# A change to a kernel

A Trainium2 kernel in Tile. Each change is traced through the code before it is run; then its result is given, and at the end why.

## The inputs

From the reference program:

~~~python
D_MODEL = 1024
BATCH = 1
SEQ = 512
DEPTH = 2
Q_BLOCK = 128
LN_EPS = 1e-5
RMS_EPS = 1e-5
N_BUCKETS = 32
MAX_DISTANCE = 2048
N_BIAS_COLS = 16
A_HEADS = 4
A_QK = 64
A_V = 128
B_PAIRS = ((128, 1), (512, 4), (2048, 16))
B_HEADS = 4
B_DIM = 64
C_HEADS = 8
C_KV_GROUPS = 2
C_DIM = 64
CMP_LEN = 32
CMP_STRIDE = 16
CMP_HIDDEN = 256
SLC_BLOCK = 64
SLC_TOP_N = 16
SLC_Q_CHUNK = 32
WIN_SIZE = 512
D_HEADS = 8
D_Q_LORA = 384
D_KV_LORA = 256
D_NOPE = 64
D_ROPE = 32
D_V = 64
ROPE_THETA = 10000.0
D_FF = 2816
CONV_W = 3
EVEN_SPLITS = (2 * A_HEADS * A_QK, 2 * A_HEADS * A_QK, A_HEADS * A_V, len(B_PAIRS) * 3 * B_HEADS * B_DIM)
EVEN_IN = sum(EVEN_SPLITS)
EVEN_OUT = A_HEADS * A_V + B_HEADS * B_DIM
ODD_SPLITS = (C_HEADS * C_DIM, 3 * 2 * C_KV_GROUPS * C_DIM, 3 * C_HEADS, D_Q_LORA, D_KV_LORA, D_ROPE)
ODD_IN = sum(ODD_SPLITS)
ODD_OUT = C_HEADS * C_DIM + D_HEADS * D_V
N_MIXERS = 2
N_LRU = (DEPTH + 1) // 2
N_RET = DEPTH // 2
D_RNN = 3 * D_MODEL // 2
CONV_W_2 = 4
def setup_inputs(seed=0):
    out = dict(first_inputs(seed))
    for name, value in second_inputs(seed + 1).items():
        if name != "x":
            out[name + "_2"] = value
    return out
def setup_inputs(seed=0):
    import zlib
    import numpy as np
    out = dict(_drawn_inputs(seed))
    spreads = {}
    factors = {'ev_lambda': 6.4,
     'ev_subln': 3.508,
     'od_q_norm': 8.0,
     'od_kv_norm': 8.0,
     'ffn_conv_b': 5.13,
     'lru_b_a_2': 8.0,
     'lru_b_x_2': 7.3,
     'od_cmp_pe': 5.679}
    for name, (base, spread) in spreads.items():
        noise = np.random.default_rng([zlib.crc32(name.encode()), seed]).standard_normal(out[name].shape)
        drawn = base * np.exp(spread * noise) if base else spread * noise
        out[name] = jnp.asarray(drawn.astype(out[name].dtype))
    for name, factor in factors.items():
        out[name] = (out[name] * factor).astype(out[name].dtype)
    return out
~~~

## The kernel

This version passes the check below. Parts that the changes do not touch are left out, as marked.

~~~python
import math
from collections import deque
from contextlib import ExitStack
import numpy as np
import concourse.bass as bass
import concourse.tile as tile
from concourse import mybir
from concourse.masks import make_identity
F32 = mybir.dt.float32
F32R = mybir.dt.float32r
AF = mybir.ActivationFunctionType
ALU = mybir.AluOpType
AX = mybir.AxisListType
ADD, SUB, MUL, MAX, MIN = ALU.add, ALU.subtract, ALU.mult, ALU.max, ALU.min
# ... lines 15 to 17 left out
BIG = 3.0e38
# ... lines 19 to 29 left out
def run(gen):
    for _ in gen:
# ... lines 32 to 62 left out
def start(gen, n):
    for _ in range(n):
        yield next(gen)
def pipeline(steps, stages, ready=None):
    depth = max(k for _, k in stages)
# ... lines 68 to 81 left out
class Core:
# ... lines 83 to 85 left out
    def __init__(self, ctx, tc, io):
        self.tc, self.nc, self.io = tc, tc.nc, io
        nc = tc.nc
        self.V, self.A, self.G, self.T = nc.vector, nc.scalar, nc.gpsimd, nc.tensor
# ... lines 90 to 116 left out
    def fr(self, *tiles):
        for t in tiles:
            kind, k, _ = self.where.pop(id(t))
            self.free[kind].append(k)
# ... lines 121 to 124 left out
    def ps(self, kind="mm"):
        q = self.kinds[kind]
        b = q[0]
        q.rotate(-1)
        return self.pp.tile([128, 512], F32, tag=f"bank{b}", name=self.name("p"))
    def unit(self, srcs, zero=0):
        self.units.append({"srcs": srcs, "left": 0, "tile": None, "zero": zero})
        return len(self.units) - 1
    def piece(self, u, view, a, b, direct=False):
        self.units[u]["left"] += 1
        self.plist.append((u, view, a, b, direct))
    def pump(self, split=True):
        while True:
# ... lines 138 to 151 left out
            if split and n < len(self.plist) and self.room():
                u, view, a, b, direct = self.plist[n]
                raw = self.units[u]["tile"]
                if raw is not None:
                    src = view(raw)
                    if direct:
                        self.live.append((u, src, None))
                    else:
                        self.live.append((None,) + self.split_piece(src, a, b))
# ... lines 161 to 169 left out
    def split_piece(self, src, a, b):
# ... lines 171 to 175 left out
        else:
# ... lines 177 to 179 left out
            for c in (0, m):
                s = self.al(F32R), self.al(F32R)
                slots.append(s)
                hi, lo = (t[:, :m * b].rearrange("p (a b) -> p a b", a=m) for t in s)
                parts.append((hi, lo, src[:, c:c + m]))
# ... lines 185 to 203 left out
    def get(self, n=1):
        for _ in range(self.held):
# ... lines 206 to 217 left out
    def mm3(self, out, lhs, rhs, start, stop):
        (lh, ll), (rh, rl) = lhs, rhs
        mm = self.T.matmul
        mm(out, lh, rh, start=start, stop=False)
        mm(out, lh, rl, start=False, stop=False)
        mm(out, ll, rh, start=False, stop=stop)
    step = 8
    def fm(self, ps, piece, kc=8, t0=0, t1=S):
        wh, wl = piece
        for k in range(kc):
            self.mm3(ps[:, t0:t1], (wh[:, k], wl[:, k]), (self.xh[:, k, t0:t1], self.xl[:, k, t0:t1]),
# ... lines 229 to 231 left out
    def fms(self, evacs, split=0):
        n = 0
        if split:
            self.flush(1)
            self.extra, self.eager = 0, False
            ws = self.get(split)
            pss = [self.ps() for _ in ws]
            for t0 in (0, 256):
                for k, (w, p) in enumerate(zip(ws, pss)):
# ... lines 241 to 254 left out
    def tm(self, lhs, kpers, n, done, tail=3, pack=False, kind="mm", before=None, extra=2, middle=None):
        if pack:
            two = [self.ps(kind), self.ps(kind)]
            pss = [two[i // 2][:, (i % 2) * 256:(i % 2) * 256 + n] for i in range(4)]
        else:
            two = [self.ps(kind) for _ in range(4)]
            pss = [p[:, :n] for p in two]
        K = sum(kpers)
        k0 = 0
        for j in range(len(kpers) - tail):
            (wh, wl), = self.get()
            for k in range(kpers[j]):
                if before:
                    before(k0 + k)
                for i in range(4):
                    self.mm3(pss[i], lhs(k0 + k, i), (wh[:, k], wl[:, k]), k0 + k == 0 and not (pack and i % 2),
# ... lines 271 to 273 left out
        if tail:
            self.extra = extra
            ws = self.get(tail)
            for i in range(4):
                k = k0
                for j, (wh, wl) in enumerate(ws):
                    if middle and i == 3 and j == MID[tail]:
                        middle()
                    for q in range(kpers[len(kpers) - tail + j]):
                        self.mm3(pss[i], lhs(k, i), (wh[:, q], wl[:, q]), k == 0, k == K - 1)
                        k += 1
                done(i, pss[i])
                yield (k - k0) * 3 * 216 * n // 512
        else:
            for i in range(4):
                if not pack:
                    done(i, pss[i])
# ... lines 291 to 293 left out
    def two_scores(self, outs, q, tiles, k, widths):
        for j, (a, b) in enumerate(((0, 0), (0, 1), (1, 0))):
            for e in range(2):
                r = slice(64 * e, 64 * e + 64)
                i, n = tiles[e], widths[e]
                self.T.matmul(outs[e][:, :n], q[a][r, i * 128:i * 128 + 128], k[b][r, :n], start=j == 0, stop=j == 2)
    def split(self, hi, lo, src, scale=None):
        if scale is None:
            self.A.copy(hi, src)
            self.V.tensor_tensor(lo, src, hi, op=SUB)
        else:
            self.A.activation(hi, src, AF.Copy if isinstance(scale, float) else AF.Identity, scale=scale)
            self.V.scalar_tensor_tensor(lo, src, scale, hi, op0=MUL, op1=SUB)
# ... lines 307 to 312 left out
    def to_xt(self, i, halves):
        for b in range(2):
            p = self.ps()
            for c in range(4):
                self.T.transpose(p[:, c * 128:(c + 1) * 128], halves[b][:, c * 128:(c + 1) * 128], self.ident)
            pv = p.rearrange("p (c t) -> p c t", c=4)
            t = slice(i * 128, (i + 1) * 128)
            self.split(self.xh[:, 4 * b:4 * b + 4, t], self.xl[:, 4 * b:4 * b + 4, t], pv)
    def rstd(self, out, var, scale, eps):
        self.A.activation(out, var, AF.Sqrt, bias=self.eps[eps], scale=scale)
        self.V.reciprocal(out, out)
    def residual(self, i, half, ps, alpha=ALPHA):
# ... lines 325 to 329 left out
    def layer_norm(self, i, gb, st):
# ... lines 331 to 337 left out
        self.A.activation(rs, mv[:, 1:2], AF.Sqrt, bias=self.eps[1e-5], scale=1.0)
# ... lines 339 to 341 left out
        self.A.activation(b, b, AF.Identity, scale=rs, bias=nb)
# ... lines 343 to 352 left out
    def rms_pre(self, i, g):
# ... lines 354 to 356 left out
        xs = self.xhalves(i)
        for b in range(2):
            self.A.activation(h[b], xs[b], AF.Square, accum_out=ss[:, b:b + 1])
        yield
        self.V.tensor_tensor(rs, ss[:, 0:1], ss[:, 1:2], op=ADD)
        self.A.activation(rs, rs, AF.Sqrt, bias=self.eps[1e-6], scale=1.0 / D)
        yield
        self.V.reciprocal(rs, rs)
        self.A.activation(h[1], xs[1], AF.Copy, scale=rs)
        self.G.tensor_tensor(h[1], h[1], g[:, 512:], op=MUL)
        self.V.scalar_tensor_tensor(h[0], xs[0], rs, g[:, :512], op0=MUL, op1=MUL)
# ... lines 368 to 370 left out
        self.pending.append((i, later))
# ... lines 372 to 375 left out
    def tail(self, i, norm, late):
        if i == 0:
            self.norms = []
        self.norms.append(norm)
# ... lines 380 to 391 left out
    def setup(self):
# ... lines 393 to 409 left out
        self.onehot = [self.al() for _ in range(3)]
# ... lines 411 to 414 left out
    def biases(self):
        nc = self.nc
        flat = self.dp.tile([16, 1536], F32, name="flat")
        for c, oh in enumerate(self.onehot):
            p = self.ps()
            self.T.matmul(p[:16], self.tbl, oh[:33], start=True, stop=True)
# ... lines 421 to 435 left out
    def param_rows(self):
# ... lines 437 to 447 left out
        for l in range(2):
# ... lines 449 to 451 left out
            ends.append(n)
# ... lines 453 to 456 left out
        ends.append(n)
# ... lines 458 to 462 left out
        ends.append(n)
        self.row_ends = ends
    def params(self):
# ... lines 466 to 468 left out
        for s, e in enumerate(ends):
            self.T.transpose(p[:, s * 128:s * 128 + e], rv[:e, s], self.ident[:e, :e])
        for s, e in enumerate(ends):
            self.V.tensor_copy(self.par[:, s, :e], p[:, s * 128:s * 128 + e])
        self.fr(rows)
    def mixer0_weights(self):
# ... lines 475 to 483 left out
        def qk(hp):
            us = []
            for base in (0, 512):
                us.append(self.unit([(lambda r, m=m: r.rearrange("p (k m n) -> p k m n", k=8, m=2)[:, :, m],
# ... lines 488 to 522 left out
    def mixer0(self):
        io, A, V, G, T = self.io, self.A, self.V, self.G, self.T
# ... lines 525 to 537 left out
        va = [self.ps("v") for _ in range(4)]
# ... lines 539 to 541 left out
        def values(*pairs):
            for j, i in pairs:
                wh, wl = self.live[j][1:]
                c = slice(i * 128, i * 128 + 128)
                for q in range(2):
                    k = 2 * j + q
                    self.mm3(va[i], (self.xh[:, k, c], self.xl[:, k, c]), (wh[:, q], wl[:, q]), k == 0, k == 7)
# ... lines 549 to 580 left out
        for j in range(2):
            V.tensor_tensor_reduce(out=lp[:, 256:320], in0=lp[:, 128 * j:128 * j + 64], in1=lp[:, 128 * j + 64:128 * j + 128],
                                   scale=1.0, scalar=0.0, op0=MUL, op1=ADD, accum_out=le[:, j:j + 1])
# ... lines 584 to 610 left out
        def dB(st):
# ... lines 612 to 615 left out
            for m in range(2):
                x = al()
                V.tensor_tensor_reduce(out=x[:, :nk], in0=st["s"][m][:, :nk], in1=strips[h][:, 384 - 128 * i:384 - 128 * i + nk],
                                       scale=-1.0, scalar=BIG, op0=ADD, op1=MIN, accum_out=nm[:, m:m + 1])
                A.activation(x[:, :nk], x[:, :nk], AF.Exp, scale=-1.0, bias=nm[:, m:m + 1], accum_out=st["den"][:, m:m + 1])
                st["p"].append(x)
# ... lines 622 to 631 left out
        def dT(st):
            p = st["t"] = self.ps("t")
            for k in range(st["i"] + 1):
                T.transpose(p[:, k * 128:k * 128 + 128], st["p"][0][:, k * 128:k * 128 + 128], self.ident)
# ... lines 636 to 640 left out
        def dD(st):
# ... lines 642 to 645 left out
            for k in range(i + 1):
                T.matmul(o[:, i * 128:i * 128 + 128], st["pt"][:, k * 128:k * 128 + 128], va[k][:, h * 128:h * 128 + 128],
# ... lines 648 to 662 left out
        def diff_end():
# ... lines 664 to 670 left out
            for h in range(4):
                p = self.ps("t")
                for j in range(4):
                    T.transpose(p[:, j * 128:j * 128 + 128], oa[h][:, j * 128:j * 128 + 128], self.ident)
# ... lines 675 to 677 left out
                A.activation(hi, p, AF.Copy, scale=g08)
# ... lines 679 to 703 left out
        def hq_evac(p, hc, ps):
            d = PD[p]
            z = Z[p, hc] = al()
            A.activation(z.rearrange("p (r j) -> p r j", r=d), perm(ps, d), AF.Copy, scale=0.125)
# ... lines 708 to 723 left out
        def scores(hc):
            pair_strips(hc)
            a, b = pst[hc]
            for p in range(3):
# ... lines 728 to 730 left out
                x = [(al(), al()) if p == 0 else al() for _ in range(2)]
                rows = slice(0, 64), slice(64, 128)
                if p == 0:
                    for i in range(4):
                        ps = [self.ps("s") for _ in range(2)]
                        k0, n = max(i - 1, 0) * 128, 256 if i else 128
                        for hd, r in enumerate(rows):
                            T.matmul(ps[hd][:, :n], z[r, i * 128:i * 128 + 128], kb[r, k0:k0 + n], start=True, stop=True)
                        for hd in range(2):
                            t, c = ((1, 256), (0, 0), (0, 256), (1, 0))[i]
                            V.tensor_tensor_reduce(out=x[hd][t][:, c:c + n], in0=ps[hd][:, :n],
                                                   in1=a[:, hd * 256 + 256 - n:hd * 256 + 256],
                                                   scale=1.0, scalar=-BIG, op0=ADD, op1=MAX,
                                                   accum_out=mst[:, 0, i, 2 * hc + hd:2 * hc + hd + 1])
                        yield 800
                else:
                    ps = [self.ps("s") for _ in range(2)]
                    for i in range(4):
                        c = slice(i * 128, i * 128 + 128)
                        for hd, r in enumerate(rows):
                            T.matmul(ps[hd][:, c], z[r, c], kb[r, c], start=True, stop=True)
# ... lines 752 to 766 left out
        def blocks(h):
            x0, x1 = SS[0, h]
            out = []
            for i in range(4):
                t, c = ((x1, 256), (x0, 0), (x0, 256), (x1, 0))[i]
                if i:
                    out.append((0, t, c, i - 1, i))
                    c += 128
                out.append((0, t, c, i, i))
            for p in (1, 2):
                for i in range(4):
                    out.append((p, SS[p, h], i * 128, i, i))
# ... lines 779 to 786 left out
        def exps(hc):
            hs = (2 * hc, 2 * hc + 1)
            for h in hs:
                for p, i, t, c, n in parts(h):
                    j = 4 * min(p, 1) + i
                    A.activation(t[:, c:c + n], t[:, c:c + n], AF.Exp, bias=nmx[hc][:, j, h % 2:h % 2 + 1],
# ... lines 793 to 801 left out
        def probs(hc):
# ... lines 803 to 811 left out
            for g in range(0, n + 2 * AHEAD, 2):
                if g < n:
                    ps = self.ps("t")
                    m = min(2, n - g)
                    for q in range(2 * m):
                        _, t, c, _, _ = bl[q // m][g + q % m]
                        T.transpose(ps[:, q * 128:q * 128 + 128], t[:, c:c + 128], self.ident)
                    pt = al()
                    (A.copy if g % 4 else V.tensor_copy)(pt[:, :m * 256], ps[:, :m * 256])
                    ahead.append((pt, m))
                if g >= 2 * AHEAD:
                    pt, m = ahead.popleft()
                    for q in range(m):
                        b = g - 2 * AHEAD + q
                        p, _, _, vi, i = bl[0][b]
                        for e in range(2):
                            c = (vi % 2) * 256 + hs[e] * 64
                            T.matmul(ocol(slice(64 * e, 64 * e + 64), p, i), vb[p, vi // 2][:, c:c + 64],
# ... lines 830 to 870 left out
    def out_proj(self, lhs, kpers, gb, alpha=ALPHA, after=None, side=None, before=None, tail=3, extra=2):
        st = [self.sm([128, 2, 6], tag="st") for _ in range(4)]
# ... lines 873 to 878 left out
        def norm(i, p):
# ... lines 880 to 884 left out
            else:
                self.pending.append((i, lambda: self.to_xt(i, self.xhalves(i))))
        run(self.tm(lhs, kpers, 512, lambda i, p: self.tail(i, norm(i, p), True), tail=tail, extra=extra,
                    middle=lambda: self.middle(0 if after else 1)))
    def shared(self, hc, stat, out, op):
        T, V, A = self.T, self.V, self.A
        hs = slice(2 * hc, 2 * hc + 2)
        V.tensor_tensor(stat[:, 1, :, hs], stat[:, 1, :, hs], stat[:, 2, :, hs], op=op)
        m = [self.al() for _ in range(2)]
        for p in range(2):
            ps = self.ps("t")
            for i in range(4):
                T.transpose(ps[:2, i * 128:i * 128 + 128], stat[:, p, i, hs], self.ident)
# ... lines 898 to 904 left out
        ps = self.ps("t")
        for p in range(2):
            src = m[0][:2].rearrange("p (j r) -> p r j", r=4)
            for i in range(4):
                c = 2 * (4 * p + i)
                x = src[:, i] if p else m[0][:2, i * 128:i * 128 + 128]
                T.transpose(ps[:, c:c + 2], x, self.ident[:2, :2])
        o = out.rearrange("p a b -> p (a b)")
        if op == MAX:
            A.activation(o, ps[:, :16], AF.Copy, scale=-1.0)
# ... lines 915 to 938 left out
    def ffn(self, l, rms=False):
        A, V, al, fr = self.A, self.V, self.al, self.fr
# ... lines 941 to 944 left out
        def g_evac(c, p):
            acc = al()
            w = [par[:, t * 22 + c:t * 22 + c + 1] for t in range(3)]
            A.activation(acc, p, AF.Identity, scale=w[2], bias=par[:, 66 + c:67 + c])
# ... lines 949 to 1016 left out
    def mixer1(self):
        io, A, V, G, T = self.io, self.A, self.V, self.G, self.T
# ... lines 1019 to 1033 left out
        xs = lambda k, i: (self.xh[:, k, i * 128:i * 128 + 128], self.xl[:, k, i * 128:i * 128 + 128])
        zc = {}
        def cmp_evac(t, p):
            for g in range(2):
                z = zc[t, g] = al()
                r = slice(64 * g, 64 * g + 64)
# ... lines 1040 to 1042 left out
        def ks_evac(br, p):
            for g in range(2):
                r, o = slice(64 * g, 64 * g + 64), slice(64 - 64 * g, 128 - 64 * g)
# ... lines 1046 to 1048 left out
        w1 = [[al() for _ in range(8)] for _ in range(2)]
        first = self.fms([lambda p, t=t, f=f: f(t, p) for f in (cmp_evac, ks_evac) for t in range(2)], split=4)
        for n, _ in enumerate(first):
# ... lines 1052 to 1060 left out
        def windows(t):
# ... lines 1062 to 1069 left out
            zps.append(zp)
        def compress():
            p = self.ps()
            for j in range(16):
                c = 256 * (j % 2)
                for t in range(2):
                    T.matmul(p[64 * t:64 * t + 64, :256], zps[t][:, j].rearrange("p a b -> p (a b)"),
                             w1[t][j // 2][:, c:c + 256], start=j == 0, stop=j == 15)
            fr(*zps, *w1[0], *w1[1])
            hid.append(al())
            A.activation(hid[0][:, :256], p[:, :256], AF.Gelu_apprx_tanh)
        def transposed():
            p = self.ps()
            for k in range(2):
                T.transpose(p[:, 128 * k:128 * k + 128], hid[0][:, 128 * k:128 * k + 128], self.ident)
            V.tensor_copy(hid[0][:, 256:], p[:, :256])
        def compressed(t):
            h = hid[0]
            p = self.ps()
            for k in range(2):
                c = 256 + 128 * k + 64 * t
                hk = h[:, c:c + 64]
                if t == 0:
                    T.matmul(p[:, :64], w2[:, t, k], hk, start=k == 0, stop=k == 1)
                else:
                    T.matmul(p[:64, :64], hk, w2[:, t, k, :64], start=k == 0, stop=k == 1)
# ... lines 1096 to 1108 left out
        def cq_done(i, p):
            A.activation(gates[:, i], p[:, :24], AF.Tanh, scale=0.5)
# ... lines 1111 to 1122 left out
        run(self.tm(xs, [2] * 4, 408, cq_done, tail=0))
        V.tensor_scalar(gates, gates, 0.5, 0.5, op0=MUL, op1=ADD)
        run(self.tm(xs, [2] * 4, 288, ck_done, tail=0))
# ... lines 1126 to 1140 left out
        def q_evac(c, p):
            qraw[c] = al()
            A.activation(qraw[c], p, AF.Copy, scale=0.125)
        lat = {}
        def latent(c):
            src, b, g = (cq, c, 1 + c) if c < 3 else (ck, c - 3, 1 + c)
            p = self.ps()
            for i in range(4):
                T.transpose(p[:, i * 128:i * 128 + 128], src[i][:, b * 128:b * 128 + 128], self.ident)
# ... lines 1150 to 1154 left out
        def scores(c):
# ... lines 1156 to 1159 left out
            for i in range(4):
                T.matmul(p[:, i * 128:i * 128 + 128], qraw[c][:, i * 128:i * 128 + 128], BD[:, c // 2], start=True, stop=True)
# ... lines 1162 to 1187 left out
        run(self.tm(xs, [4, 4], 256, vs_done, tail=0, pack=True))
# ... lines 1189 to 1195 left out
        def queries(b):
            run(self.tm(lx(0), [2, 1], 384, lambda i, p: A.activation(qt[:, i, 384 * b:384 * b + 384], p, AF.Copy, scale=96 ** -0.5), tail=0))
# ... lines 1198 to 1218 left out
        tmp = [al() for _ in range(4)]
# ... lines 1220 to 1227 left out
        def values(i, kind):
            p = self.ps(kind)
            for k in range(2):
                self.mm3(p, lx(3)(k, i), (vh[:, k], vl[:, k]), k == 0, k == 1)
# ... lines 1232 to 1240 left out
        def weights(g):
            p = self.ps("x")
            for i in range(4):
                T.transpose(p[:, i * 128:i * 128 + 128], sc[:, i, 4 * g:4 * g + 4].rearrange("p h c -> p (h c)"), self.ident)
            pc.append(al())
# ... lines 1246 to 1250 left out
        def sB(st):
# ... lines 1252 to 1254 left out
            for e, i in enumerate(st["i"]):
                nk = 128 * i + 128
                x = al()
                V.tensor_tensor_reduce(out=x[:, :nk], in0=st["s"][e][:, :nk], in1=st["bias"][e][:, 384 - 128 * i:384 - 128 * i + nk],
                                       scale=-1.0, scalar=BIG, op0=ADD, op1=MIN, accum_out=nm[:, e:e + 1])
                A.activation(x[:, :nk], x[:, :nk], AF.Exp, scale=-1.0, bias=nm[:, e:e + 1], accum_out=st["den"][:, e:e + 1])
                st["p"].append(x)
            if st["last"]:
                fr(*st["free"]())
        def sB2(st):
            r = self.sm([128, 2], tag="r")
            V.reciprocal(r, st["den"])
            for e, i in enumerate(st["i"]):
# ... lines 1268 to 1272 left out
        def sT(st):
            st["t"] = []
            for e, i in enumerate(st["i"]):
                p = self.ps("t")
                for k in range(i + 1):
                    T.transpose(p[:, k * 128:k * 128 + 128], st["p"][e][:, k * 128:k * 128 + 128], self.ident)
                st["t"].append(p)
            fr(*st["p"])
        def sE(st):
            st["pt"] = [al(), al()]
            for e, i in enumerate(st["i"]):
                nk = 128 * i + 128
                (A.copy if e else V.tensor_copy)(st["pt"][e][:, :nk], st["t"][e][:, :nk])
        def sD(st):
            if st["first"]:
                self.o_acc = self.ps(st["bank"])
                if st["cmp"] is not None:
                    for e in range(2):
                        T.matmul(self.o_acc[64 * e:64 * e + 64], st["cmp"][e], pc[st["g"]], start=True, stop=False)
            o = self.o_acc
            for k in range(max(st["i"]) + 1):
                for e, i in enumerate(st["i"]):
                    if k <= i:
                        T.matmul(o[64 * e:64 * e + 64, i * 128:i * 128 + 128], st["v"](k, e), st["pt"][e][:, k * 128:k * 128 + 128],
# ... lines 1297 to 1308 left out
        def prep(h, which, kind="x"):
            src = (qt, kt)[which]
            p = self.ps(kind)
            for i in range(4):
                T.transpose(p[:96, i * 128:i * 128 + 128], src[:, i, 96 * h:96 * h + 96], self.ident)
            prepped.append((h, which, p))
# ... lines 1315 to 1326 left out
        def mA(st):
# ... lines 1328 to 1337 left out
            for e, i in enumerate(st["i"]):
# ... lines 1339 to 1341 left out
                c = slice(i * 128, i * 128 + 128)
                self.mm3(p[:, :ns], (q[0][:96, c], q[1][:96, c]), (k[0][:96, :ns], k[1][:96, :ns]), True, True)
                st["s"].append(p)
# ... lines 1345 to 1364 left out
        for hp in range(4):
            for n, i in enumerate(PAIRS):
                steps.append(dict(hp=hp, n=n, i=i, gate=None, bias=(causal, causal), first=n == 0, last=n == 3, y=4 + hp,
# ... lines 1368 to 1386 left out
        def cA(st):
            hp, n, br = st["hp"], st["n"], st["br"]
            st["bias"] = [strips[hp][:, 512 * e:512 * e + 512] for e in range(2)]
            st["s"] = []
            kk = KS[br, hp // 2]
            for e, i in enumerate(st["i"]):
                p = self.ps("s")
                ns = max(128 * i + 128, 256)
                for j, q in enumerate(qs[hp, e]):
                    T.matmul(p[:, :ns], q[:, i * 128:i * 128 + 128], kk[:, :ns], start=j == 0, stop=j == 1)
                st["s"].append(p)
# ... lines 1398 to 1407 left out
        for hp in range(4):
            g = hp // 2
            for n, i in enumerate(PAIRS):
                for br in range(2):
                    steps.append(dict(
# ... lines 1413 to 1428 left out
    def out_proj_rms(self, lhs, kpers, g, after=None, before=None, store=None, tail=3, extra=2):
        A, V, al, fr = self.A, self.V, self.al, self.fr
# ... lines 1431 to 1441 left out
        def norm(i, p):
# ... lines 1443 to 1450 left out
            A.activation(rs, rs, AF.Sqrt, bias=self.eps[1e-6], scale=1.0 / D)
# ... lines 1452 to 1454 left out
            for h, (x, q) in enumerate(((xa, oa), (xb, t))):
# ... lines 1456 to 1464 left out
    BDP = ((0, 0), (0, 1), (1, 0), (1, 1), (1, 2), (2, 1), (2, 2))
# ... lines 1466 to 1469 left out
    def lru_weights(self):
        io = self.io
        w = io["lru_w_in_2"][0].rearrange("(k p) n -> p k n", p=128)
        def ins(j0, j1):
            js = self.lru_order(j0, j1)
            for n in range(0, len(js), 2):
                u = self.unit([(lambda r, m=m: r.rearrange("p (k m n) -> p k m n", k=8, m=2)[:, :, m],
                                w[:, :, D_RNN * g + 128 * j:D_RNN * g + 128 * j + 128]) for m, (g, j) in enumerate(js[n:n + 2])])
                for m in range(2):
                    self.piece(u, lambda r, m=m: r.rearrange("p (k m n) -> p k m n", k=8, m=2)[:, :, m], 8, 128)
        def gates(grp):
            srcs = []
            for m, nm in enumerate(("lru_w_a_2", "lru_w_x_2")):
                for b in range(4):
                    parts = [(max(96 * b, 128 * c), min(96 * b + 96, 128 * c + 128)) for c in range(3)]
                    for ci in range(3):
                        for co in range(3):
                            (r0, r1), (n0, n1) = parts[ci], parts[co]
                            if r0 < r1 and n0 < n1:
                                c = 896 * m + 128 * self.BDP.index((co, ci)) + n0 - 128 * co
                                srcs.append((lambda r, c=c, r0=r0, r1=r1, n0=n0, n1=n1, ci=ci: r[r0 - 128 * ci:r1 - 128 * ci, c:c + n1 - n0],
                                             io[nm][0, 4 * grp + b, r0 - 96 * b:r1 - 96 * b, n0 - 96 * b:n1 - 96 * b]))
            u = self.unit(srcs, zero=1792)
            for m in range(2):
                self.piece(u, lambda r, m=m: r[:, 896 * m:896 * m + 896].rearrange("p (k n) -> p k n", k=7), 7, 128)
        ins(0, 4)
        for grp in range(4):
            gates(grp)
            ins(3 * grp + 4, min(3 * grp + 7, 12))
        self.tm_weights(io["lru_w_out_2"][0], 12)
    def lru_params(self):
        A, V = self.A, self.V
        par = self.par[:, 2]
        sp = self.decays = self.const.tile([128, 2, 12], F32, name="sp")
        hb = self.hb = self.const.tile([128, 24], F32, name="hb")
        V.tensor_scalar(hb, par[:, 60:84], 0.5, None, op0=MUL)
        lam = par[:, 84:96]
        t = [self.sm([128, 12], tag=f"sp{j}", bufs=1) for j in range(4)]
        V.tensor_scalar(t[0], lam, -1.0, None, op0=MUL)
        V.tensor_tensor(t[1], t[0], lam, op=MAX)
        A.activation(t[1], t[1], AF.Exp, scale=-1.0)
        V.tensor_scalar(t[2], t[1], 2.0, None, op0=ADD)
        V.reciprocal(t[2], t[2])
        V.tensor_tensor(t[1], t[1], t[2], op=MUL)
        V.tensor_tensor(t[2], t[1], t[1], op=MUL)
        V.memset(t[3], 1.0 / 17)
        for n in (15, 13, 11, 9, 7, 5, 3, 1):
            V.tensor_tensor(t[3], t[3], t[2], op=MUL)
            V.tensor_scalar(t[3], t[3], 1.0 / n, None, op0=ADD)
        V.tensor_tensor(t[3], t[3], t[1], op=MUL)
        V.tensor_scalar(t[3], t[3], 2.0, None, op0=MUL)
        V.tensor_scalar(t[0], t[0], 0.0, None, op0=MAX)
        V.tensor_tensor(t[0], t[0], t[3], op=ADD)
        V.tensor_scalar(sp[:, 0], t[0], 4.0, None, op0=MUL)
        V.tensor_scalar(sp[:, 1], t[0], -4.0, None, op0=MUL)
    def lru(self):
        A, V, G, T = self.A, self.V, self.G, self.T
        al, fr = self.al, self.fr
        par = self.par[:, 2]
        self.banks({"mm": range(8)})
        post = self.bcast(self.io["norm_post_2"][0])
        pre = self.bcast(self.io["norm_pre_2"][1])
        sp, hb = self.decays, self.hb
        yT = {}
        xc, xs, sg = {}, {}, {}
        late = []
        def xb_evac(j, p):
            acc = xc[j] = al()
            w = [par[:, 12 * k + j:12 * k + j + 1] for k in range(4)]
            A.activation(acc, p, AF.Identity, scale=w[3], bias=par[:, 48 + j:49 + j])
            for k in (2, 1, 0):
                d = 3 - k
                V.scalar_tensor_tensor(acc[:, d:], p[:, :S - d], w[k], acc[:, d:], op0=MUL, op1=ADD)
            late.append(j)
        def split_xc():
            while late:
                j = late.pop()
                hi, lo = al(F32R), al(F32R)
                self.split(hi, lo, xc[j])
                xs[j] = hi, lo
        def gate_evac(j, p):
            s = sg[j] = al()
            A.activation(s, p, AF.Tanh, scale=0.5)
            V.scalar_tensor_tensor(s, s, 1.0, p, op0=ADD, op1=MUL)
        def ins(j0, j1, split=0):
            def evac(g, j, p):
                split_xc()
                (xb_evac, gate_evac)[g](j, p)
            return self.fms([lambda p, g=g, j=j: evac(g, j, p) for g, j in self.lru_order(j0, j1)], split=split)
        a, tt, uu = {}, {}, {}
# ... lines 1560 to 1576 stand in the diff
                A.activation(a2, a[j], AF.Square)
                V.scalar_tensor_tensor(tr, a2, 1.0, tr, op0=ADD, op1=MUL)
                V.scalar_tensor_tensor(u, u, 1.0, xc[j], op0=ADD, op1=MUL)
                fr(a2, xc[j])
                tt[j], uu[j] = tr, u
            for j in js:
                fr(*xs[j])
        def scans(js):
            for j in js:
                A.activation(tt[j], tt[j], AF.Sqrt)
            yield
            for j in js:
                V.scalar_tensor_tensor(tt[j], uu[j], 0.5, tt[j], op0=MUL, op1=MUL)
                V.tensor_tensor_scan(uu[j], a[j], tt[j], 0.0, op0=MUL, op1=ADD)
                V.scalar_tensor_tensor(uu[j], uu[j], 0.5, sg[j], op0=MUL, op1=MUL)
                hi, lo = al(F32R), al(F32R)
                self.split(hi, lo, uu[j])
                yT[j] = hi, lo
                fr(tt[j], uu[j], a[j], sg[j])
                yield
        run(ins(0, 4, SPL))
        self.pool_lo = True
        side = iter(())
        for grp in range(4):
            js = range(3 * grp, 3 * grp + 3)
            gates(js)
            side = chain(side, scans(js))
            for n, _ in enumerate(ins(3 * grp + 4, min(3 * grp + 7, 12))):
                if n in ((0, 1, 3, 5) if grp < 2 else LSTEPS):
                    next(side)
        self.out_proj_rms(lambda k, i: [t[:, i * 128:i * 128 + 128] for t in yT[k]], [2] * 6, post, lambda i: self.rms_pre(i, pre),
                          before=lambda k: next(side, None))
        for y in yT.values():
            fr(*y)
        fr(post, pre)
    def ret_weights(self):
        w = self.io["ret_w_in_2"][0].rearrange("(k p) n -> p k n", p=128)
        for h in range(4):
            for base in (0, 1024):
                u = self.cols(w, base + 256 * h, 256)
                for q in range(2):
                    self.piece(u, lambda r, q=q: r.rearrange("p (k n) -> p k n", k=8)[:, :, q * 128:q * 128 + 128], 8, 128)
            for base in (2048, 4096):
                for k0 in (0, 4):
                    u = self.cols(w, base + 512 * h, 512, k0, 4)
                    for q in (0, 2):
                        self.piece(u, lambda r, q=q: r.rearrange("p (k n) -> p k n", k=4)[:, q:q + 2], 2, 512)
        self.tm_weights(self.io["ret_w_out_2"][0], 16)
    def ret(self):
        A, V, G, T = self.A, self.V, self.G, self.T
        al, fr = self.al, self.fr
        self.banks({"mm": range(8)})
        post = self.bcast(self.io["norm_post_2"][1])
        rot = [al(), al()]
        for j in range(2):
            self.nc.sync.dma_start(rot[j], self.io["rot"][j])
        xs = lambda k, i: (self.xh[:, k, i * 128:i * 128 + 128], self.xl[:, k, i * 128:i * 128 + 128])
        y = {}
        yT = {}
        def turn(c):
            if c >= 16 or c in yT:
                return
            h = c // 4
            p = self.ps("x")
            for i in range(4):
                T.transpose(p[:, i * 128:i * 128 + 128], y[h, i][:, 128 * (c % 4):128 * (c % 4) + 128], self.ident)
            hi, lo = al(F32R), al(F32R)
            self.split(hi, lo, p)
            yT[c] = hi, lo
            if c % 4 == 3:
                for i in range(4):
                    fr(y.pop((h, i)))
        for h in range(4):
            decay = al()
            self.nc.sync.dma_start(decay, self.io["decay"][h])
            qk = {}
            half = {}
            def rotary(w, c, p):
                half[c] = p
                if c == 0:
                    return
                t = [al() for _ in range(4)]
                for d, (x, r) in zip(t, ((0, 0), (1, 1), (1, 0), (0, 1))):
# ... lines 1660 to 1672 left out
            run(self.tm(xs, [2] * 4, 512, v_done, tail=0))
            st = []
            for k in range(4):
                q0 = min(128 * k, 256)
                p = self.ps()
                for c in range(2):
                    self.mm3(p[:, q0:], [t[:, 128 * k:128 * k + 128] for t in qk[1, c]], [t[:, q0:] for t in qk[0, c]], c == 0, c == 1)
# ... lines 1680 to 1685 left out
                st.append((hi, lo))
# ... lines 1687 to 1690 left out
            def gate_done(i, p):
                s = sg[i] = al()
                A.activation(s, p, AF.Tanh, scale=0.5)
                V.scalar_tensor_tensor(s, s, 1.0, p, op0=ADD, op1=MUL)
            run(self.tm(xs, [2] * 4, 512, gate_done, tail=0))
# ... lines 1696 to 1700 left out
            for i in range(4):
                p = self.ps()
                for k in range(i + 1):
                    c = 128 * (i - k)
                    self.mm3(p, [t[:, c:c + 128] for t in st[k]], vv[k], k == 0, k == i)
# ... lines 1706 to 1718 left out
        def store(i, h):
            c = slice(512 * h, 512 * h + 512)
# ... lines 1721 to 1740 left out
        row = np.where((dist >= 0) & (dist <= most) & (dist % every == 0), bucket(dist * d), 32)
# ... lines 1742 to 1756 left out
def body(tc, io, out, stages=range(6)):
    with ExitStack() as ctx:
# ... lines 1759 to 1772 left out
        if stages[0] < 4:
            for i in range(4):
                k.pending.append((i, lambda i=i: k.to_xt(i, k.xhalves(i))))
# ... lines 1776 to 1789 left out
def kernel(**inputs):
# ... lines 1791 to 1796 left out
    for n, a in given.items():
        arrays[f"in_{n}_dram"] = a
        io[n] = nc.dram_tensor(f"in_{n}_dram", a.shape, mybir.dt.from_np(a.dtype), kind="ExternalInput").ap()
# ... lines 1800 to 1804 left out
~~~

## The check

Each version is built for the chip and then run in the instruction-level simulator with its race detector on. The run must end, and the outputs must be finite and agree with the reference within bounds. A version can fail by a data race, a semaphore race, a deadlock, NaN or inf, wrong values, a read of memory that it has not written, or a refusal by the build. The simulator fills memory that was never written with NaN and refuses most reads of bytes that still belong to an earlier tile. Tile gives a tile its slot at its first write; tiles of one tag take their slots in the order in which the code first writes them, while other ready work may be reordered; a deadlock over slots is found when the kernel is built. The race detector takes semaphore waits and drains, with what follows from them, as order. Queue order serves between TensorE's matmuls and transposes, except in the row-tile case below; on another engine it does not order a compute instruction's write after an earlier compute instruction's read, whatever the distance. It also counts as data races, when nothing orders them, two engines on one PSUM bank and 32-partition quadrant, reads included; two matmuls from different row tiles of one tiling mode into one bank and quadrant; and two Pool instructions in which different Q7 cores both read or both write the same 16 partitions, the cores being counted from each operand's start partition. A wait on an engine's compute instruction covers its earlier compute instructions. Most reads of SBUF or PSUM bytes last written under another tensor's name are refused, padding included.

## Change 1, to the kernel above

~~~diff
--- before.py
+++ after.py
@@ -1560,17 +1560,24 @@
         def gates(js):
             split_xc()
             ws = self.get(2)
+            pss = [[self.ps() for _ in ws] for _ in js]
+            def beside(pair, start, stop):
+                for g, w in enumerate(ws):
+                    for q, (x, y) in enumerate(((0, 0), (0, 1), (1, 0))):
+                        for e, (co, ci) in enumerate(pair):
+                            r = slice(64 * e, 64 * e + 64)
+                            T.matmul(pss[co][g], w[x][r, self.BDP.index((co, ci))], xs[js[ci]][y][r],
+                                     start=q == 0 and co in start, stop=q == 2 and co in stop)
+            beside(((0, 1), (1, 0)), (0, 1), ())
             for c, j in enumerate(js):
-                pss = []
-                for wh, wl in ws:
-                    p = self.ps()
-                    use = [(n, ci) for n, (co, ci) in enumerate(self.BDP) if co == c]
-                    for q, (n, ci) in enumerate(use):
-                        self.mm3(p, (wh[:, n], wl[:, n]), xs[js[ci]], q == 0, q == len(use) - 1)
-                    pss.append(p)
+                n = self.BDP.index((c, c))
+                for p, (wh, wl) in zip(pss[c], ws):
+                    self.mm3(p, (wh[:, n], wl[:, n]), xs[j], c == 2, c == 0)
+            beside(((1, 2), (2, 1)), (), (1, 2))
+            for c, j in enumerate(js):
                 tr, a[j], u = al(), al(), al()
-                A.activation(tr, pss[0], AF.Tanh, scale=0.5, bias=hb[:, j:j + 1])
-                A.activation(u, pss[1], AF.Tanh, scale=0.5, bias=hb[:, 12 + j:13 + j])
+                A.activation(tr, pss[c][0], AF.Tanh, scale=0.5, bias=hb[:, j:j + 1])
+                A.activation(u, pss[c][1], AF.Tanh, scale=0.5, bias=hb[:, 12 + j:13 + j])
                 A.activation(a[j], tr, AF.Exp, scale=sp[:, 1, j:j + 1], bias=sp[:, 1, j:j + 1])
                 A.activation(tr, tr, AF.Tanh, scale=sp[:, 0, j:j + 1], bias=sp[:, 0, j:j + 1])
                 a2 = al()
~~~

### Trace

1. The diff has one hunk, in `gates(js)` of `lru`.
- `pss` now takes six `self.ps()` tiles up front (3 output chunks × 2 gates) instead of two per chunk; kind "mm", tags `bank0`..`bank7`, shape [128, 512] fp32.
- New `beside`: the off-diagonal blocks run as 64-row matmuls, e=0 on partitions 0:64, e=1 on 64:128.
- First call: pairs (co,ci) = (0,1), (1,0), start for co 0 and 1.
- Diagonal `mm3` with full 128 rows; start for c==2, stop for c==0.
- Second call: pairs (1,2), (2,1), stop for co 1 and 2.
- The two Tanh evacuations read `pss[c][0]`, `pss[c][1]` after all matmuls.

2. Do the half-row slices keep every non-zero weight row? `parts = [(max(96*b, 128*c), min(96*b+96, 128*c+128))]`.
- b=0 covers 0..96: chunk 0 only.
- b=1 covers 96..192: chunk 0 rows 96..128, chunk 1 rows 0..64.
- b=2 covers 192..288: chunk 1 rows 64..128, chunk 2 rows 0..32.
- b=3 covers 288..384: chunk 2 rows 32..128.
The destination rows are `r0 - 128 * ci : r1 - 128 * ci`, so rows follow ci.
- (0,1): ci=1, b=1, rows 0..64. It is e=0, r=0:64. Covered.
- (1,0): ci=0, b=1, rows 96..128. It is e=1, r=64:128. Covered.
- (1,2): ci=2, b=2, rows 0..32. It is e=0, r=0:64. Covered.
- (2,1): ci=1, b=2, rows 64..128. It is e=1. Covered.
The dropped rows held only the zero fill (`zero=1792` = 2×896). The rows still read are a subset of those read before, so no new bytes are touched.

3. Operand indices. `ws` holds (wh, wl) pairs of shape [128, 7, 128]; `w[x][r, n]` is [64, 128]. `BDP.index` gives 1, 2, 4, 5 for the four pairs and 0, 3, 6 for the diagonals. `(x, y)` runs (0,0), (0,1), (1,0): wh·hi, wh·lo, wl·hi, the three terms of `mm3`. `xs[js[ci]][y][r]` is [64, 512] and starts on the same partition as the weight slice, 0 or 64. For grp=3, `js = range(9, 12)`, `js[1]` = 10, `js[2]` = 11; `co` indexes `pss` 0..2. The slices keep float32r and sit in SBUF; `two_scores` has the same shape of call. By the Trainium skill, "TensorE: Matmul & The Clock Gate", the row tile follows the operands' start partition, so e=0 is row tile 0 and e=1 is row tile 64.

4. Accumulation flags, for each gate g.
- `pss[0][g]`: (0,1) q=0 start, q=1, q=2; then diagonal, stop on the last. Set {(0,1), (0,0)} matches `BDP` for co=0.
- `pss[1][g]`: (1,0) q=0 start; diagonal with no flags; (1,2) stop at q=2. Three blocks, as before.
- `pss[2][g]`: diagonal starts (`c == 2`); (2,1) stops at q=2.
Each tile has exactly one start, it comes first, and it writes all 128 partitions × 512 columns. Each tile is its own bank, so no start clears another group's bits. The sums equal the old ones up to fp32 ordering.

5. PSUM slots. `self.banks({"mm": range(8)})` gives eight rotating tags, and six consecutive `ps()` calls give six distinct ones: from b, `pss[0]` = b, b+1; `pss[1]` = b+2, b+3; `pss[2]` = b+4, b+5. Earlier tiles on those tags belong to the preceding `ins`, whose evacuations `xb_evac` and `gate_evac` are traced before `gates` and need nothing from it. For grp=2 the following `ins(10, 12)` and for grp=3 the empty `ins(13, 12)` take later tags, and those wait only on evacuations already traced. No slot cycle forms. SBUF `al()` use is the same three-plus-one per chunk.

6. Row tiles within one call. In the first call e=0 writes `pss[0][g]` and e=1 writes `pss[1][g]`; in the second e=0 writes `pss[1][g]` and e=1 writes `pss[2][g]`. Neighbouring matmuls go to different banks, so concurrency inside a call is harmless.

7. Row tiles across the two calls. Does any bank take writes from both 64-row tiles?
- `pss[0][g]`: row tile 0 only, plus full-row matmuls.
- `pss[2][g]`: row tile 64 only, plus full-row matmuls.
- `pss[1][g]`: (1,0) from row tile 64 in the first call, then (1,2) from row tile 0 in the second. Both have K=64, M=128, so one tiling mode, and both write all four quadrants of the same bank.
The Trainium skill, "PSUM — Partial Sum Buffer", states that different row tiles may not access one bank at the same time, that software must synchronise them, and that such pairs raised the collision error when measured. The check counts this pair as a race unless something it accepts as order lies between.

8. What lies between? For g=1: the last (1,0) matmul, then 18 full-row diagonal matmuls (3 chunks × 2 gates × 3), three of them into this bank, then the six matmuls of g=0, then (1,2) q=0. Two readings exist.
- Chained queue order: (1,0) → diagonal is a different tiling mode and so ordered by the queue; diagonal → (1,2) likewise. A full-row matmul needs the rows of both tiles, and matmuls complete in program order. On this reading the diagonal `mm3` into `pss[1][g]` separates the pair, and that is what its placement achieves.
- Pairwise: queue order does not serve across row tiles, and only a semaphore wait or drain covering the first call's matmuls counts. No TensorE wait on a TensorE instruction is printed. The evacuations now all follow the second call, so no wait on a ScalarE read of these banks falls in between. The start into `pss[2][g]` waits for an old reader, which predates the first call's matmuls and covers none of them.
The check words transitivity as following from waits and drains, and names the matmul pair without an exception for an intervening matmul. Whether the detector's record of the bank keeps the earlier row tile after a full-row write is not printed. On the stated rule the pair stands unordered, first at grp=0, `pss[1][0]`.

9. Remaining places. ScalarE reads each bank after its last matmul under Tile's semaphores, and no VectorE access to these banks exists. `fr(*xs[j])` still follows all uses. `hb[:, j:j + 1]` and `hb[:, 12 + j:13 + j]` are unchanged. The weights from `self.get(2)` are consumed before the next `get`.

10. Weighing. Values, flags, written bytes, slots and operand legality all close. The single open item is step 7: rows 64:128 (1,0) and rows 0:64 (1,2) into bank `pss[1][g]`. The only candidate closing line is the diagonal `self.mm3(p, (wh[:, n], wl[:, n]), xs[j], c == 2, c == 0)`, which gives queue order and no semaphore. If that counts, the version passes with correct values. The check's rule withholds queue order across row tiles, so the forecast leans to a data race on PSUM, with a pass a close second.

Verdict before the run: it fails with a data race (chance of passing: 45 in 100).

### Result

The version failed with a data race.

~~~text
PsumBankConflict: PSUM bank conflict (core 0): PE WRITE(p2107_11720) and the earlier PE WRITE(p2107_11720) both use PSUM bank 6, partitions 0-31, and nothing orders them: the earlier instruction is PE instruction #6999 and engine PE is only synchronized with PE instructions through #6945. PSUM collision: two Tensor Engine matmuls from different row tiles (stationary operands at SBUF partitions 64 and 0, tiling mode 64x128) write the same PSUM bank quadrant (partitions 0-127 and 0-127) without ordering. The PE array runs different row tiles of one tiling mode concurrently; on trn2 this is NRT error 1004 (PSUM_COLLISION) at 4 or more fp32 columns per matmul and silently wrong sums at 1-2 columns.
Prior Instruction I-11729 :  PE Matmult out=[dt.float32@p2107_11720_set:[[512, 128], [1, 512]]] in=[dt.float32r@s2074_11501_set+32768:[[512, 64], [1, 512]], dt.float32r@lo2082_11569_set+57600:[[896, 64], [1, 128]]] start_tensor_calc=False stop_tensor_calc=False tile_size=(64, 128) tile_position=(64, 0) 
Current Instruction I-11754 :  PE Matmult out=[dt.float32@p2107_11720_set:[[512, 128], [1, 512]]] in=[dt.float32r@s2089_11634_set:[[512, 64], [1, 512]], dt.float32r@hi2081_11568_set+512:[[896, 64], [1, 128]]] start_tensor_calc=False stop_tensor_calc=False tile_size=(64, 128) tile_position=(0, 0) 
~~~

## Trying a fix

Step 7 found it: `p2107_11720`, bank 6, is `pss[1][0]`. I-11729, row tile 64, is block (1, 0); I-11754, row tile 0, is (1, 2). PE was synchronized only through #6945, before #6999. Running (1, 2) over full rows leaves that bank one half-row tile, without an extra bank.

~~~diff
--- before.py
+++ after.py
@@ -1565,6 +1565,6 @@
                 for g, w in enumerate(ws):
                     for q, (x, y) in enumerate(((0, 0), (0, 1), (1, 0))):
-                        for e, (co, ci) in enumerate(pair):
-                            r = slice(64 * e, 64 * e + 64)
+                        for co, ci in pair:
+                            r = slice(64, 128) if ci < co else slice(0, 64)
                             T.matmul(pss[co][g], w[x][r, self.BDP.index((co, ci))], xs[js[ci]][y][r],
                                      start=q == 0 and co in start, stop=q == 2 and co in stop)
@@ -1574,5 +1574,8 @@
                 for p, (wh, wl) in zip(pss[c], ws):
                     self.mm3(p, (wh[:, n], wl[:, n]), xs[j], c == 2, c == 0)
-            beside(((1, 2), (2, 1)), (), (1, 2))
+            beside(((2, 1),), (), (2,))
+            n = self.BDP.index((1, 2))
+            for p, (wh, wl) in zip(pss[1], ws):
+                self.mm3(p, (wh[:, n], wl[:, n]), xs[js[2]], False, True)
             for c, j in enumerate(js):
                 tr, a[j], u = al(), al(), al()
~~~

Bank `pss[0][g]` now sees half rows only from tile 0, while `pss[1][g]` and `pss[2][g]` see them only from tile 64. Full-row matmuls are another tiling mode, served by queue order. Each tile keeps one start and one stop, and (1, 2) adds only zero-filled rows. Reuse of a bank waits for its Tanh reader. The residual risks are an unseen slot problem from the six early tiles and changed rounding; a pass is very likely. Chance of passing: 90 in 100.

The patched version passed the check.

The pass agrees with the count above: no accumulation group now takes half-row matmuls from both row tiles. The patch cures the fault but gives up one of the two side-by-side pairs: (1, 2) runs on full rows, and (2, 1) keeps its 64 rows without a partner. The patched version was not run on a chip.

## Why change 1 failed

The deciding rule is the check's: two row tiles of one tiling mode on one bank and quadrant need a semaphore wait or a drain between them, and the full-row diagonal `mm3` earned no credit. The Trainium skill, "PSUM — Partial Sum Buffer", agrees that software must synchronise row tiles. Before the change every matmul here used full rows, so no such pair existed. Harm on a chip is not shown: matmuls start and complete in program order and 18 full-row ones intervene.

The trace in hindsight. Step 7 decided it and holds. The result settles the doubt of step 8: the intervening full-row `mm3` gives the detector no order.

Step 5, "Earlier tiles on those tags belong to the preceding `ins`", is likely wrong from grp=1 on. With six tiles from `ins(4, 7)` and eight tags, two of the six tags were last held by the previous `gates`; at grp=3, four were. That count rests on the left-out `lru_order` and `fms` lines, and it changed nothing.

Step 8's claim that the start into `pss[2][g]` covers none of the first call agrees with the message's synchronisation count. Its `pss[1][0]` fits the ids: as the third of six tiles, 11720 puts the last tile at 11723 and the sixth matmul, the last (1, 0) one of gate 0, at 11729. Its grp=0 is only likely, since the message names no group. The patched version keeps full-row matmuls between half-row ones, and passes because no accumulation group then takes both halves; a bank may meet the other half in a later group, after the wait for its Tanh reader.

To carry over. When full-row matmuls are split into 64-row halves, list for each PSUM tile every row tile that writes it over the whole accumulation group, not only neighbouring matmuls. This check refuses two row tiles of one mode on one bank quadrant without a semaphore or drain, even with full-row matmuls queued between them.
